# A change to a kernel

A Trainium2 kernel in raw Bass. Each change is traced through the code before it is run; then its result is given, and at the end why.

## The inputs

From the reference program:

~~~python
D_MODEL = 1024
BATCH = 1
SEQ = 256
DEPTH = 2
MEM_LEN = 256
HEAD_DIM = 64
LRU_WIDTH = 256
LRU_BLOCKS = 4
LRU_BLOCK = LRU_WIDTH // LRU_BLOCKS
CONV_WIDTH = 4
LRU_C = 8.0
FOX_HEADS = 8
FOX_WIDTH = FOX_HEADS * HEAD_DIM
RET_HEADS = 4
RET_WIDTH = RET_HEADS * HEAD_DIM
MIX_WIDTH = LRU_WIDTH + FOX_WIDTH + RET_WIDTH
SPLIT_SIZES = (LRU_WIDTH, LRU_WIDTH, FOX_WIDTH, FOX_WIDTH, FOX_WIDTH, FOX_HEADS, RET_WIDTH, RET_WIDTH, RET_WIDTH, RET_WIDTH)
IN_WIDTH = sum(SPLIT_SIZES)
CROSS_HEADS = 4
CROSS_HEAD_DIM = D_MODEL // CROSS_HEADS
D_FF = ((8 * D_MODEL + 3 * 256 - 1) // (3 * 256)) * 256
Q_BLOCK = 128
RET_CHUNK = 128
ROPE_THETA = 10000.0
EPS = 1e-6
NSA_HEADS = 8
NSA_KV_HEADS = 2
CMP_LEN = 32
CMP_STRIDE = 16
CMP_HIDDEN = 256
SLC_LEN = 64
SLC_TOPN = 16
NSA_WINDOW = 512
FORCE_SCORE = 1e4
SB_HEADS = 4
SWA_HEADS = 4
SWA_KV_HEADS = 2
SWA_WINDOW = 128
NUM_BUCKETS = 32
MAX_DISTANCE = 128
N_BIAS_HEADS = NSA_HEADS + SWA_HEADS
D_FF_2 = 2816
NORM_EPS = 1e-6
def setup_inputs(seed=0):
    out = dict(first_inputs(seed))
    for name, value in second_inputs(seed + 1).items():
        if name != "x":
            out[name + "_2"] = value
    return out
def setup_inputs(seed=0):
    import zlib
    import numpy as np
    out = dict(_drawn_inputs(seed))
    spreads = {}
    factors = {'post_mix_g': 2.709,
     'b_rg': 8.0,
     'b_ig': 8.0,
     'pre_cross_g': 3.152,
     'post_cross_g': 2.76,
     'pre_ffn_g': 2.673,
     'post_ffn_g': 3.909,
     'ffn1_norm_2': 8.0,
     'mix_norm_2': 8.0,
     'nsa_q_norm_2': 8.0,
     'nsa_k_norm_2': 8.0,
     'nsa_cmp_k_w1_2': 2.901,
     'nsa_cmp_k_w2_2': 2.865,
     'swa_q_norm_2': 8.0,
     'swa_k_norm_2': 8.0,
     'swa_sinks_2': 42.338,
     'ffn2_norm_2': 8.0}
    for name, (base, spread) in spreads.items():
        noise = np.random.default_rng([zlib.crc32(name.encode()), seed]).standard_normal(out[name].shape)
        drawn = base * np.exp(spread * noise) if base else spread * noise
        out[name] = __import__('jax').numpy.asarray(drawn.astype(out[name].dtype))
    for name, factor in factors.items():
        out[name] = (out[name] * factor).astype(out[name].dtype)
    return out
~~~

## The kernel

This version passes the check below. Parts that the changes do not touch are left out, as marked.

~~~python
from contextlib import ExitStack, contextmanager
import numpy as np
import concourse.bass as bass
from concourse import mybir
F32 = mybir.dt.float32
F32R = mybir.dt.float32r
I32 = mybir.dt.int32
ACT = mybir.ActivationFunctionType
ALU = mybir.AluOpType
AX = mybir.AxisListType
P = 128
D = 1024
KT = D // P
# ... lines 14 to 22 left out
COLS = 256
SLOT = KT * COLS
HK = KT // 2
RING = 4
# ... lines 27 to 32 left out
def columns(**widths):
    at, out = 0, {}
    for name, w in widths.items():
# ... lines 36 to 40 left out
SM2, SM2_W = columns(ffn1=KT, mix=KT, ffn2=KT, nsa_q=1, nsa_k=1, swa_q=1, swa_k=1, sinks=4,
                     cmp_pos=16, w2k=128, w2v=128, w_gate=KT * 24)
SM_W = max(SM1_W, SM2_W)
CON, CON_W = columns(ident=P, blk=P, tri=P, rot=P, causal=S, strict=P, decay=4 * S, strict_add=P, inv_freq=1,
                     late=1, mem_g=KT)
EARLY, EARLY_W = columns(onehot=VEC, nsel=8 * P)
class Counter:
    def __init__(self, loops, name, step=1):
        self.loops, self.name, self.step = loops, name, step
        self.sem = loops.nc.alloc_semaphore(name)
        self.done = 0
        loops.counters.append(self)
    def did(self, instruction):
        instruction.then_inc(self.sem, self.step)
        self.done += self.step
        return self.at(self.done)
    def at(self, value):
        return Mark(self, value, tuple(self.loops.open))
    def now(self):
        return self.at(self.done)
# ... lines 61 to 87 left out
class Loops:
# ... lines 89 to 92 left out
    def run(self, rounds, engines=mybir.ALL_ENGINES):
# ... lines 94 to 107 left out
        for c in self.counters:
            add = c.done - loop.start.get(c.name, 0)
            loop.found[c.name] = add
            c.done = loop.start.get(c.name, 0) + rounds * add
# ... lines 112 to 115 left out
class Engine:
    def __init__(self, loops, eng, name):
        self.eng, self.counter, self.passed = eng, Counter(loops, "steps_" + name), {}
        self.settled = loops.nc.alloc_semaphore("settled_" + name)
        loops.engines.append(self)
    def wait(self, *marks):
        for m in marks:
            if m is None:
                continue
            if isinstance(m, (list, tuple)):
                self.wait(*m)
                continue
            key = (m.counter.name, m.loops)
            if m.value <= self.passed.get(key, 0):
                continue
            self.passed[key] = m.value
            self.eng.wait_ge(m.counter.sem, m.number())
    def did(self, instruction):
        return self.counter.did(instruction)
    def settle(self):
        self.eng.sem_inc(self.settled)
    def now(self):
        return self.counter.now()
def build(nc, A, known, final):
    L = Loops(nc, known, final)
    pe, act, dve, pool = (Engine(L, e, n) for e, n in (
        (nc.tensor, "pe"), (nc.scalar, "act"), (nc.vector, "dve"), (nc.gpsimd, "pool")))
    T, AC, V, G = nc.tensor, nc.scalar, nc.vector, nc.gpsimd
    def sb(name, shape, dt=F32):
        return nc.alloc_sbuf_tensor(name, shape, dt)[tuple(slice(None) for _ in shape)]
    def sb_at(name, shape, dt, offset):
        return nc.alloc_sbuf_tensor_at(name, shape, dt, offset=offset)[tuple(slice(None) for _ in shape)]
# ... lines 148 to 150 left out
    proj = sb_at("proj", [P, 13, 2, COLS], F32, base)
# ... lines 152 to 155 left out
    xc, lru_r, lru_i, lru_a, lru_t, lru_u, lru_h, lru_g = (
# ... lines 157 to 166 left out
    y_hi, y_lo = sb("y_hi", [P, KT, S], F32R), sb("y_lo", [P, KT, S], F32R)
# ... lines 168 to 175 left out
    logit = [sb(f"logit{i}", [P, 2, 512]) for i in range(2)]
    probT = [sb(f"probT{i}", [P, 2, 512]) for i in range(2)]
    stat = sb("stat", [P, 8, 32])
    f8 = act_t[0:8]
    tbl34 = sb("tbl34", [34, 12])
    avg = sb("avg", [P, P])
    eps_t = sb("eps_t", [P, 2])
    kv_c = sb("kv_c", [P, 16 + 2 * HD])
    rows_8 = sb_at("rows_8", [8, 8 * P], F32, base + 45056)
    cos, sin = (sb_at(n, [P, S], F32, base + 45056 + 4096 + at) for n, at in (("cos", 0), ("sin", 1024)))
    onehot = sb_at("onehot", [34, VEC], F32, lru_at[3])
    c_late, c_early = xn, sq.rearrange("p a s -> p (a s)")[:, 0:8 * P].rearrange("p (h s) -> p h s", h=8)
    bank = [nc.alloc_psum_tensor(f"bank{i}", [P, 512], F32)[:, :] for i in range(8)]
    two = lambda b: b.rearrange("p (a s) -> p a s", a=2)
    dense = [two(bank[0]), two(bank[1])]
    acc = [two(bank[i]) for i in range(2, 6)]
    misc = [two(bank[6]), two(bank[7])]
    def c(name):
        return con[:, CON[name]]
    loaded = [Counter(L, f"loaded{r}", 16) for r in range(RING)]
    used = Counter(L, "halves_used")
    hi_done, lo_done = Counter(L, "halves_hi"), Counter(L, "halves_lo")
    stream = A["stream"]
    def load(n, r):
# ... lines 200 to 210 left out
    def split():
        for _ in range(2):
# ... lines 213 to 215 left out
            free = used.at(m - RING + 1) if m >= RING else None
            act.wait(loaded[r].now(), free)
            hi = hi_done.did(AC.activation(w_hi[r], raw[r], ACT.Copy))
            dve.wait(hi, free)
# ... lines 220 to 254 left out
    got_con, got_x, got_small = Counter(L, "got_con", 16), Counter(L, "got_x", 16), Counter(L, "got_small", 16)
    got_mem, got_pos, got_bias = Counter(L, "got_mem", 16), Counter(L, "got_pos", 16), Counter(L, "got_bias", 16)
    con_in = got_con.did(AC.dma_start(con, A["con"]))
    mem_in = got_mem.did(AC.dma_start(xn, A["mem"]))
    x_in = got_x.did(AC.dma_start(x, A["x"]))
    small_next = logit[1].rearrange("p a c -> p (a c)")[:, 0:SM_W]
    def fetch_small(n):
        return got_small.did(G.dma_start(small_next, A["small"][bass.ds(n, 1)].rearrange("o p c -> (o p) c")))
    got_small.did(G.dma_start(small_next, A["small"][0]))
    pos_raw = stat.rearrange("p a b -> p (a b)").bitcast(I32)
    pos_in = got_pos.did(G.dma_start(pos_raw, A["positions"]))
    bias_in = got_bias.did(G.dma_start(tbl34, A["rel_bias"]))
    early_in = got_bias.did(G.dma_start(onehot, A["early"][0:34, EARLY["onehot"]]))
    early_in = got_bias.did(G.dma_start(rows_8, A["early"][0:8, EARLY["nsel"]]))
    ones_set = pool.did(G.memset(ones, 1.0))
    avg_set = pool.did(G.memset(avg, 1.0 / D))
    row_set = pool.did(G.memset(ones_row, 1.0))
    def bias_vectors():
# ... lines 273 to 277 left out
        return wrote_vec.did(G.dma_start(A["skew"].rearrange("(p h v) -> h p v", h=12, v=VEC),
                                         vec_sb.unsqueeze(1).broadcast_to([12, P, VEC])))
    wrote_vec = Counter(L, "wrote_vec", 16)
# ... lines 281 to 283 left out
    pool.did(G.memset(eps_t[:, 0:1], EPS))
    eps_set = pool.did(G.memset(eps_t[:, 1:2], 1.0))
# ... lines 286 to 291 left out
    def sum_squares(src_of, after, adder):
        for b in range(4):
            act.wait(after[b])
            m = act.did(AC.activation(sq[:, pair_of(b), :], src_of(b), ACT.Square))
            if b:
                adder.wait(m)
                m = adder.did(adder.eng.tensor_tensor(sq[:, 0:2, :], sq[:, 0:2, :], sq[:, pair_of(b), :], ALU.add))
# ... lines 299 to 305 left out
    def inverse_root(src, w, ready, bias=eps):
        act.wait(ready)
# ... lines 308 to 310 left out
    def norm_in(gain, hi, lo, update, free):
        load_sqrt()
        updated, his, marks = [], [], []
        act.wait(free)
        dve.wait(free)
# ... lines 316 to 346 left out
    def norm_add(gain, ready, scaled=False):
# ... lines 348 to 350 left out
        ms = mean_square(sum_squares(lambda b: acc[b], ready, dve), misc[0][:, 0, :])
        if scaled:
            dve.wait(m, ms)
            m = dve.did(V.tensor_tensor(root[:, 1, :], misc[0][:, 0, :], root[:, 1, :], ALU.add))
# ... lines 355 to 357 left out
        def update(b):
# ... lines 359 to 363 left out
            return dve.did(V.tensor_tensor(x[:, pair_of(b), :], x[:, pair_of(b), :], sq[:, pair_of(b), :], ALU.add))
        return update
    def split_out(hi, lo, psum, ready):
        act.wait(ready)
# ... lines 368 to 370 left out
    def ffn(gain, update, last_ahead, free=None):
        before = [pe.now(), act.now(), dve.now()]
        fed, summed = norm_in(gain, xn_hi, xn_lo, update, free)
# ... lines 374 to 378 left out
        def silu(got):
            dve.wait(got, dve.now())
# ... lines 381 to 394 left out
        with L.run(FF // COLS - 1) as loop:
# ... lines 396 to 405 left out
        _, last_hidden = hidden(FF // COLS - 1, slot_T(dense[1], xn_hi, xn_lo), act.now())
# ... lines 407 to 418 left out
        with L.run((n - 3) // 2) as loop:
# ... lines 420 to 427 left out
        for ct in range(KT):
# ... lines 429 to 432 left out
            if ct % 2:
                complete.append(used.now() if ct == KT - 1 else pe.did(mm))
        return complete
    def out_projection(hi, lo, ready, first_free, all_ready=None):
        pe.wait(ready, first_free)
        return [slot_T(acc[b], hi, lo, fed=[None, None, all_ready, None]) for b in range(4)]
    mem_g = c("mem_g")
    act.wait(mem_in, eps_set, con_in)
    dve.wait(con_in)
# ... lines 442 to 448 left out
                                               ALU.mult, ALU.mult))
        act.wait(n)
        h = act.did(AC.activation(mem_hi[:, pair_of(b), :], xn[:, pair_of(b), :], ACT.Copy))
        dve.wait(h)
        mem_ready = dve.did(V.tensor_tensor(mem_lo[:, pair_of(b), :], xn[:, pair_of(b), :],
                                            mem_hi[:, pair_of(b), :].bitcast(F32), ALU.subtract))
    TWO_PI = 2 * np.pi
    C1 = 6.28125
    C2 = float((np.array([TWO_PI - C1], np.float32).view(np.uint32) & np.uint32(0xfffff000)).view(np.float32)[0])
# ... lines 458 to 485 stand in the diff
    def out_rows(dst, r, got):
        act.wait(got)
        for rt in range(ST):
            m = act.did(AC.activation(dst[:, rt, :], dense[r][:, rt, :], ACT.Copy, scale=scale_col[:, rt:rt + 1]))
        return m
    def causal_values(out, v_of, pT, first=True, last=True):
        T.matmul(out, v_of(0), pT[:, 0:S], start=first, stop=False, skip_group_check=True)
        return T.matmul(out[:, P:S], v_of(1), pT[:, S:S + P], start=False, stop=last, skip_group_check=True)
    def slot_of(t, n):
# ... lines 495 to 497 left out
    def start_layer():
        dve.wait(got_small.now(), pe.now(), act.now(), pool.now())
        m = dve.did(V.tensor_copy(small, small_next))
        for e in (dve, act, pe, pool):
            e.wait(m, pe.now(), act.now(), pool.now())
    skew_out = bias_vectors()
    split()
    with L.run(DEPTH) as layer:
        l = layer.i
        sm = lambda name: small[:, SM1[name]]
        start_layer()
        free = {0: dve.now(), 1: dve.now()}
        fed, summed = norm_in(sm("pre_mix"), xn_hi, xn_lo, lambda b: x_in, None)
# ... lines 511 to 514 left out
        for r in range(2):
            out_T(proj[:, r, :, :], r, got[r])
        with L.run(3) as loop:
            for r in range(2):
                pe.wait(loop.last(f"out{r}", dve.counter))
                loop.keep(f"out{r}", out_T(slot_of(proj, loop.i * 2 + (2 + r)), r, slot_T(dense[r], xn_hi, xn_lo)))
        pe.wait(dve.now())
        ly_done = out_T(proj[:, 8, :, :], 0, slot_T(dense[0], xn_hi, xn_lo))
        forget = slot_T(dense[1], xn_hi, xn_lo, cts=(0,))
        pe.wait(ly_done)
# ... lines 525 to 530 stand in the diff
        z = dve.did(V.tensor_scalar(f8[:, 0, :], f8[:, 0, :], small[0:8, SM1["fox_b"]], 0.0, ALU.add, ALU.min))
        act.wait(a)
        a = act.did(AC.activation(f8[:, 1, :], f8[:, 1, :], ACT.Exp, scale=-1.0))
        act.wait(a)
        a = act.did(AC.activation(f8[:, 1, :], f8[:, 1, :], ACT.Ln, bias=one[0:8]))
        dve.wait(z, a)
        m = dve.did(V.tensor_tensor(f8[:, 0, :], f8[:, 0, :], f8[:, 1, :], ALU.subtract))
        dve.wait(m)
# ... lines 539 to 548 stand in the diff
            m = pe.did(T.matmul(acc[h % 4][:, 0, :], nsel, f8[:, 1, :], start=True, stop=True))
            dve.wait(m)
            dve.did(V.tensor_tensor(c_late[:, h, :], acc[h % 4][:, 0, :], c("causal"), ALU.add))
            read[h] = dve.did(V.tensor_tensor(c_early[:, h, :], acc[h % 4][:, 0, 0:P], c("causal")[:, P:S], ALU.add))
        pe.wait(v0_done)
        rv_done = out_rows(proj[:, 12, :, :], 0, slot_rows(dense[0], xn_hi, xn_lo))
        pe.wait(v1_done, rv_done, mem_ready)
        free = {0: rv_done, 1: v1_done}
        filled = []
        mem_kv = [proj[:, 9, :, :], probT[0][:, 1, :], probT[1][:, 1, :], logit[0][:, 1, :],
                  proj[:, 7, :, :], proj[:, 8, :, :], xc, lru_r]
        mem_kv = [t if len(t.shape) == 3 else t.rearrange("p (a s) -> p a s", a=2) for t in mem_kv]
        def memory_slot():
            n = len(filled)
            read_memory_slot()
            pe.wait(free[n % 2])
            filled.append((slot_T if n < 4 else slot_rows)(dense[n % 2], mem_hi, mem_lo))
        def read_memory_slot():
            if filled:
                n = len(filled) - 1
                act.wait(filled[n], dve.now())
                free[n % 2] = act.did(AC.activation(mem_kv[n], dense[n % 2], ACT.Copy))
        lx, ly = proj[:, 7, :, :], proj[:, 8, :, :]
        dve.wait(ly_done)
        for ct in range(2):
            w = lambda n: small[:, SM1["conv_w"].start + 2 * n + ct:SM1["conv_w"].start + 2 * n + ct + 1]
            m = dve.did(V.tensor_scalar(xc[:, ct, :], lx[:, ct, :], w(3), sm("conv_b")[:, ct:ct + 1], ALU.mult, ALU.add))
            for n in (2, 1, 0):
                back = 3 - n
                dve.wait(m)
                m = dve.did(V.scalar_tensor_tensor(xc[:, ct, back:S], lx[:, ct, 0:S - back], w(n), xc[:, ct, back:S],
                                                   ALU.mult, ALU.add))
        xc_done = m
        pe.wait(xc_done)
        for dst, name in ((misc[0], "w_rg"), (misc[1], "w_ig")):
            for ct in range(2):
                m = T.matmul(dst[:, ct, :], sm(name)[:, ct * P:(ct + 1) * P], xc[:, ct, :], start=True, stop=True)
        gated = pe.did(m)
        act.wait(gated)
        for dst, src, b in ((lru_r, misc[0], "b_rg"), (lru_i, misc[1], "b_ig")):
            for ct in range(2):
                m = act.did(AC.activation(dst[:, ct, :], src[:, ct, :], ACT.Sigmoid, bias=sm(b)[:, ct:ct + 1]))
        memory_slot()
        st = lambda n, w=2: stat[:, n, 0:w]
        a = act.did(AC.activation(st(0), sm("lam"), ACT.Abs))
# ... lines 594 to 597 left out
        sp0 = dve.did(V.tensor_scalar(st(1), sm("lam"), -1.0, 0.0, ALU.mult, ALU.max))
        dve.wait(sp0, a)
        sp0 = dve.did(V.tensor_tensor(st(1), st(1), st(0), ALU.add))
# ... lines 601 to 612 left out
        m = dve.did(V.scalar_tensor_tensor(lru_u, lru_u, 1.0, lru_t, ALU.add, ALU.mult))
        act.wait(m)
        m = act.did(AC.activation(lru_u, lru_u, ACT.Sqrt))
        g = act.did(AC.activation(lru_g, ly, ACT.Gelu_apprx_tanh))
        m2 = dve.did(V.tensor_tensor(lru_i, lru_i, xc, ALU.mult))
        dve.wait(m, m2)
        m = dve.did(V.tensor_tensor(lru_u, lru_u, lru_i, ALU.mult))
        dve.wait(m)
        for ct in range(2):
            m = dve.did(V.tensor_tensor_scan(lru_h[:, ct, :], lru_a[:, ct, :], lru_u[:, ct, :], 0.0, ALU.mult, ALU.add))
        dve.wait(m, g)
        m = dve.did(V.tensor_tensor(lru_h, lru_h, lru_g, ALU.mult))
        split_out(y_hi[:, 0:2, :], y_lo[:, 0:2, :], lru_h, m)
        memory_slot()
        rq, rk, rg = proj[:, 4, :, :], proj[:, 5, :, :], proj[:, 6, :, :]
        rot_done = []
        for n, src in enumerate((rq, rk)):
            m = pe.did(T.matmul(misc[n].rearrange("p a s -> p (a s)"), c("rot"), src.rearrange("p a s -> p (a s)"),
                                start=True, stop=True))
            dve.wait(m)
            dst = (lru_a, lru_t)[n]
            other = (lru_u, lru_h)[n]
            dve.wait(act.now())
            a1 = dve.did(V.tensor_tensor(dst, src, cos.unsqueeze(1).broadcast_to([P, 2, S]), ALU.mult))
            a2 = dve.did(V.tensor_tensor(other, misc[n], sin.unsqueeze(1).broadcast_to([P, 2, S]), ALU.mult))
            dve.wait(a2)
            rot_done.append(dve.did(V.tensor_tensor(dst, dst, other, ALU.add)))
        def fox_scores(h):
            q, k = proj[head_rows(h), h // 4, (h // 2) % 2, :], proj[head_rows(h), 2 + h // 4, (h // 2) % 2, :]
            out = acc[h % 2].rearrange("p a s -> p (a s)")
            pe.wait(scored.get(h - 2))
# ... lines 644 to 646 left out
        def fox_softmax(h, ready):
# ... lines 648 to 650 left out
            dve.wait(ready, transposed.get(h - 2))
            dve.settle()
            dve.did(V.tensor_tensor_reduce(lg[:, 0:S], src[:, 0:S], c_late[:, h, :], 1.0, LOWEST, ALU.add, ALU.max, s4[:, 0, 0:1]))
            m = dve.did(V.tensor_tensor_reduce(lg[:, S:S + P], src[:, S:S + P], c_early[:, h, :], 1.0, LOWEST,
                                               ALU.add, ALU.max, s4[:, 0, 1:2]))
            scored[h] = m
# ... lines 657 to 668 left out
        def causal_transpose(n, lg, dst_bank, dst, ready, free):
            pe.wait(ready, free)
# ... lines 671 to 674 left out
            act.wait(m, free)
            return act.did(AC.activation(dst[:, 0:384], dst_bank[:, 0:384], ACT.Copy))
        scored, transposed, valued, ysplit, probs, pTs = {}, {}, {}, {}, {}, {}
        dve.wait(skew_out)
        for n in range(8 + 2):
# ... lines 680 to 688 left out
            if n >= 2:
# ... lines 690 to 692 left out
                v = lambda kt: proj[:, 10 + h // 4, kt, (h % 4) * HD:(h % 4 + 1) * HD]
                valued[h] = pe.did(causal_values(o[head_rows(h), :], v, probT[h % 2][:, 0, :]))
                if h % 2:
                    ysplit[h // 2] = split_out(y_hi[:, 2 + h // 2, :], y_lo[:, 2 + h // 2, :], o, valued[h])
# ... lines 697 to 699 left out
        for h in range(4):
# ... lines 701 to 709 left out
            v = lambda kt: proj[:, 12, kt, h * HD:(h + 1) * HD]
# ... lines 711 to 724 left out
        act.wait(m)
        m = act.did(AC.activation(lru_h, yr, ACT.Square))
        pe.wait(m)
        var = pe.did(T.matmul(bank[7], c("blk"), lru_h.rearrange("p a s -> p (a s)"), start=True, stop=True))
        r = inverse_root(bank[7], 512, var)
        memory_slot()
        sg = act.did(AC.activation(lru_g, rg, ACT.Silu))
        dve.wait(r)
        m = dve.did(V.tensor_tensor(yr, yr, rinv, ALU.mult))
        dve.wait(m, sg)
        m = dve.did(V.tensor_tensor(yr, yr, lru_g, ALU.mult))
        ret_done = split_out(y_hi[:, 6:8, :], y_lo[:, 6:8, :], yr, m)
        read_memory_slot()
        got = out_projection(y_hi, y_lo, fox_done, yr_read, ret_done)
        update = norm_add(sm("post_mix"), got)
        fed, summed = norm_in(sm("pre_cross"), xn_hi, xn_lo, update, None)
        for n in range(4):
            pe.wait(free.get(n))
            got = slot_T(dense[n % 2], xn_hi, xn_lo, fed=fed if n == 0 else None)
            if n == 0:
                dve.wait(norm_scale(summed))
            free[n + 2] = out_T(proj[:, n, :, :], n % 2, got)
        pe.wait(free[4], free[5])
        scored, transposed, valued, ysplit, probs, pTs = {}, {}, {}, {}, {}, {}
        for n in range(4 + 2):
            if n < 4:
                h = n
                pe.wait(scored.get(h - 2))
                for rt in range(2):
                    for dt in range(2):
                        m = T.matmul(acc[h % 2][:, rt, :], proj[:, h, dt, rt * P:(rt + 1) * P], mem_kv[h][:, dt, :],
# ... lines 756 to 758 left out
                dve.wait(m, scored.get(h - 2))
# ... lines 760 to 766 left out
                scored[h] = m
# ... lines 768 to 784 left out
            if n >= 2:
# ... lines 786 to 788 left out
                    for kt in range(2):
                        m = T.matmul(misc[h % 2][:, dt, :], mem_kv[4 + h][:, kt, dt * P:(dt + 1) * P],
                                     probT[h % 2][:, 0, kt * S:(kt + 1) * S], start=kt == 0, stop=kt == 1)
                valued[h] = pe.did(m)
                ysplit[h] = split_out(y_hi[:, 2 * h:2 * h + 2, :], y_lo[:, 2 * h:2 * h + 2, :], misc[h % 2], valued[h])
        got = out_projection(y_hi, y_lo, ysplit[3], None)
        pool.wait(got)
        fetch_small(l + 1)
        got = ffn(sm("pre_ffn"), norm_add(sm("post_cross"), got), True)
        update = norm_add(sm("post_ffn"), got, True)
        for b in range(4):
            x_ready = update(b)
    got_table = Counter(L, "got_table", 16)
    pool.wait(skew_out, pe.now())
    by_row = A["skew"][P - 1:P - 1 + P * (12 * VEC - 1)].rearrange("(p v) -> p v", v=12 * VEC - 1)
    got_table.did(G.dma_start(table[:, 0:11, :], by_row[:, 0:11 * VEC].rearrange("p (h v) -> p h v", v=VEC)[:, :, 0:S]))
    table_in = got_table.did(G.dma_start(table[:, 11, :], by_row[:, 11 * VEC:11 * VEC + S]))
    got_y2 = x_ready
    with L.run(DEPTH) as layer:
        l = layer.i
        sm = lambda name: small[:, SM2[name]]
        start_layer()
        wg = sm("w_gate").rearrange("p (k n) -> p k n", k=KT)
        wg_ready = dve.did(V.tensor_tensor(wg, wg, sm("mix").unsqueeze(2).broadcast_to([P, KT, 24]), ALU.mult))
        def half_ffn(gain, update, last_ahead, free=None):
            got = ffn(gain, update, last_ahead, free)
            def add(b):
# ... lines 816 to 818 left out
                return dve.did(V.tensor_tensor(x[:, pair_of(b), :], x[:, pair_of(b), :], sq[:, pair_of(b), :], ALU.add))
            return add
        update = half_ffn(sm("ffn1"), lambda b: None, True)
        fed, summed = norm_in(sm("mix"), xn_hi, xn_lo, update, pe.now())
        free, slots_out = {0: None, 1: None}, {}
        def project(slot, form=slot_T):
            r = slot % 2
            pe.wait(free[r])
            out = out_T if form is slot_T else out_rows
            slots_out[slot] = free[r] = out(proj[:, slot, :, :], r, form(dense[r], xn_hi, xn_lo))
# ... lines 829 to 831 left out
        slots_out[0] = free[0] = out_T(proj[:, 0, :, :], 0, got)
# ... lines 833 to 846 left out
        def squares(tiles, ready):
            n, w = norm_n[0], tiles.shape[1]
            norm_n[0] += 1
            dst = sq[:, 2 * (n % 4):2 * (n % 4) + w, :]
            act.wait(ready, squares_read.get(n - 4))
            return n, act.did(AC.activation(dst, tiles, ACT.Square))
        squares_read, roots_read = {}, {}
        def head_norm(tiles, gain, squared):
            n, m = squared
            w = tiles.shape[1]
            b = bank[4 + n % 2]
            pe.wait(m, roots_read.get(n - 2))
            squares_read[n] = m = pe.did(T.matmul(
                b[:, 0:w * S], c("blk"), sq[:, 2 * (n % 4):2 * (n % 4) + w, :].rearrange("p a s -> p (a s)"),
                start=True, stop=True))
            act.wait(m, root_read[0])
            roots_read[n] = m = act.did(AC.activation(root_f[:, 0:w * S], b[:, 0:w * S], ACT.Sqrt, bias=eps))
            dve.wait(m, root_read[1])
            root_read[0] = m = dve.did(V.reciprocal(rinv_f[:, 0:w * S], root_f[:, 0:w * S]))
            dve.wait(m)
            root_read[1] = dve.did(V.scalar_tensor_tensor(tiles, tiles, gain, rinv[:, 0:w, :], ALU.mult, ALU.mult))
            return root_read[1]
# ... lines 869 to 875 left out
        def cmp_parts(which):
            return [t[:, 2 * which:2 * which + 2, :].rearrange("p a s -> p (a s)")[:, 0:16 * cmp_w]
                    .rearrange("p (t n) -> p t n", n=cmp_w) for t in (y_hi, y_lo)]
        def cmp_blocks(which, ready):
            src = proj[:, 3, which, :]
            dve.wait(ready, parts.get(0))
# ... lines 882 to 889 left out
            for g in range(2):
                pos = small[:, SM2["cmp_pos"]].unsqueeze(2).broadcast_to([P, 16, N_CMP])
                m = dve.did(V.tensor_tensor(blocks[:, :, g * N_CMP:(g + 1) * N_CMP],
                                            blocks[:, :, g * N_CMP:(g + 1) * N_CMP], pos, ALU.add))
            parts[which] = split_out(*cmp_parts(which), blocks, m)
        hid_rows = [logit[0][0:cmp_w, 0, S * n:S * (n + 1)] for n in range(2)]
        def cmp_hidden(which, part):
            out = bank[2][0:cmp_w, 0:COLS]
            pe.wait(parts[which], parts.get(("hid", 0)))
            for half, r in halves():
                for k in range(HK):
                    b = [t[:, part * KT + half * HK + k, :] for t in cmp_parts(which)]
                    mm = products(out, b, tile(r, k, slice(0, COLS)), part == half == k == 0)
                m = used.did(mm)
            if part == 1:
                act.wait(m)
                parts[("hid", which)] = act.did(AC.activation(hid_rows[which], out, ACT.Silu))
# ... lines 907 to 932 left out
        def cmp_k_norm(ready):
            pe.wait(ready)
            m = pe.did(T.matmul(misc[0][:, 1, 0:N_CMP], c("blk"), k_root, start=True, stop=True))
            act.wait(m)
            m = act.did(AC.activation(k_root, misc[0][:, 1, 0:N_CMP], ACT.Sqrt, bias=eps))
            dve.wait(m)
            m = dve.did(V.reciprocal(k_root, k_root))
            dve.wait(m)
            return dve.did(V.scalar_tensor_tensor(kc, kc, sm("nsa_k"), k_root, ALU.mult, ALU.mult))
        m = slots_out[3]
        cmp_blocks(0, m)
        s0, s1, s2 = (squares(proj[:, n, :, :], m) for n in range(3))
        project(4)
        head_norm(proj[:, 0, :, :], sm("nsa_q"), s0)
        project(5)
        cmp_blocks(1, m)
        head_norm(proj[:, 1, :, :], sm("nsa_q"), s1)
        cmp_hidden(0, 0)
        project(6)
        head_norm(proj[:, 2, :, :], sm("nsa_k"), s2)
        cmp_hidden(0, 1)
        s3 = squares(proj[:, 6, :, :], slots_out[6])
        pe.wait(free[1])
        got = swa_kv(dense[1], xn_hi, xn_lo)
        dve.wait(got)
        k7 = dve.did(V.tensor_tensor(proj[:, 7, 0, :], dense[1][:, 0, :], scale, ALU.mult))
        act.wait(got, k7)
        for rt in range(ST):
            m = act.did(AC.activation(proj[:, 7, 1, rt * P:(rt + 1) * P], dense[1][:, 1, rt * P:(rt + 1) * P], ACT.Copy,
                                      scale=scale_col[:, rt:rt + 1]))
        slots_out[7] = free[1] = m
        s4 = squares(proj[:, 7, 0:1, :], slots_out[7])
        head_norm(proj[:, 6, :, :], sm("swa_q"), s3)
        cmp_turn(0)
        cmp_hidden(1, 0)
        k_in = cmp_out(0)
        project(8, slot_rows)
        head_norm(proj[:, 7, 0:1, :], sm("swa_k"), s4)
        cmp_k_norm(k_in)
        cmp_hidden(1, 1)
        gate24 = stat[:, 4:6, 0:24]
        pe.wait(wg_ready)
        pe.wait(roots_read[4])
        for rt in range(2):
            for k in range(KT):
                mm = T.matmul(bank[4][:, rt * 24:(rt + 1) * 24], x[:, k, rt * P:(rt + 1) * P], wg[:, k, :],
                              start=k == 0, stop=k == KT - 1)
        gate_in = pe.did(mm)
        cmp_turn(1)
        project(9, slot_rows)
        cmp_out(1)
        act.wait(gate_in)
# ... lines 985 to 988 left out
        def gate_slot():
            n = next(gate_slots)
            read_gate_slot()
            pe.wait(free[n % 2])
            pending.append((n, slot_T(dense[n % 2], xn_hi, xn_lo)))
        def read_gate_slot():
            if pending:
                n, got = pending.pop()
                free[n % 2] = out_T(gates[:, 2 * n:2 * n + 2, :], n % 2, got)
        CL, CE = slice(384, 384 + N_CMP), slice(384 + N_CMP, 384 + N_CMP + N_CMP0)
        scored, transposed, valued, ysplit, pTs = {}, {}, {}, {}, {}
        for e in (pe, act, dve):
            e.wait(pe.now(), act.now(), dve.now())
        def nsa_scores(h):
            g, t = h // 4, h % 4
            pr = slice(g * HD, (g + 1) * HD)
            q = proj[pr, t // 2, t % 2, :]
            pe.wait(scored.get(h - 1))
            for b in range(2):
                k, out = proj[pr, 2, b, :], bank[2 + b]
# ... lines 1009 to 1016 left out
        def nsa_exps(h, ready):
            lg = logit[h % 2]
            s6 = stat[:, 0:4, 8 * (h % 2):8 * (h % 2) + 6]
            dve.wait(ready, transposed.get(h - 2))
            dve.settle()
            for n, (b, cols, tc) in enumerate(spans):
                m = dve.did(V.tensor_tensor_reduce(lg[:, b, cols], bank[2 + b][:, cols], table[:, h, tc], 1.0, LOWEST,
                                                   ALU.add, ALU.max, s6[:, 0, n:n + 1]))
            scored[h] = m
# ... lines 1026 to 1032 left out
        def nsa_weights(h, ready):
            lg = logit[h % 2]
            s6 = stat[:, 0:4, 8 * (h % 2):8 * (h % 2) + 6]
            dve.wait(ready, gate_ready)
# ... lines 1037 to 1047 left out
        def nsa_transpose(h, ready):
            lg = logit[h % 2]
            pe.wait(ready, pTs.get(h - 1))
# ... lines 1051 to 1064 left out
        def nsa_values(h):
# ... lines 1066 to 1070 left out
            for b in range(2):
                v = lambda kt: proj[:, 8, kt, b * P + g * HD:b * P + (g + 1) * HD]
                causal_values(o, v, probT[h % 2][:, b, :], b == 0, False)
            T.matmul(o[:, 0:P], vc[0:N_CMP0, pr], cp[0:N_CMP0, 0:P], start=False, stop=False, skip_group_check=True)
            valued[h] = pe.did(T.matmul(o[:, P:S], vc[:, pr], cp[:, P:S], start=False, stop=True, skip_group_check=True))
            ysplit[h] = split_out(y_hi[pr, t, :], y_lo[pr, t, :], o, valued[h])
        for n in range(8 + 2):
            if 1 <= n < 9:
                w = nsa_weights(n - 1, e)
            if n < 8:
# ... lines 1081 to 1093 stand in the diff
            e.wait(nsa_end)
        def swa_scores(h):
            g, t = h // 2, h % 2
            pr = slice(g * HD, (g + 1) * HD)
            q, k, out = proj[pr, 6, t, :], proj[pr, 7, 0, :], bank[2]
            pe.wait(scored.get(h - 1))
            T.matmul(out[:, 0:S], q[:, P:S], k, start=True, stop=True)
            return pe.did(T.matmul(out[:, S:S + P], q[:, 0:P], k[:, 0:P], start=True, stop=True))
        def swa_exps(h, ready):
            out, lg, s4 = bank[2], logit[0][:, h % 2, :], stat[:, 0:4, 16 + 4 * (h % 2):18 + 4 * (h % 2)]
            e2 = stat[:, 0, 18 + 4 * (h % 2):20 + 4 * (h % 2)]
            sink = sm("sinks")[:, h:h + 1]
            dve.wait(ready, transposed.get(h - 2))
            dve.settle()
            dve.did(V.tensor_tensor_reduce(lg[:, 0:S], out[:, 0:S], table[:, 8 + h, :], 1.0, LOWEST,
                                           ALU.add, ALU.max, s4[:, 0, 0:1]))
            m = dve.did(V.tensor_tensor_reduce(lg[:, S:S + P], out[:, S:S + P], table[:, 8 + h, P:S], 1.0, LOWEST,
                                               ALU.add, ALU.max, s4[:, 0, 1:2]))
            scored[h] = m
# ... lines 1113 to 1122 left out
        def swa_weights(h, ready):
            lg, s4 = logit[0][:, h % 2, :], stat[:, 0:4, 16 + 4 * (h % 2):18 + 4 * (h % 2)]
            e2 = stat[:, 0, 18 + 4 * (h % 2):20 + 4 * (h % 2)]
            dve.wait(ready)
            m = dve.did(V.tensor_tensor(s4[:, 3, :], s4[:, 2, :], e2, ALU.add))
# ... lines 1128 to 1132 left out
        def swa_transpose(h, ready):
            pe.wait(ready, pTs.get(h - 1))
# ... lines 1135 to 1139 left out
        def swa_values(h):
# ... lines 1141 to 1144 left out
            v = lambda kt: proj[:, 7, 1, kt * P + g * HD:kt * P + (g + 1) * HD]
            valued[h] = pe.did(causal_values(o, v, probT[0][:, h % 2, :]))
            ysplit[h] = split_out(y_hi[pr, 6 + t, :], y_lo[pr, 6 + t, :], o, valued[h])
        zt, spt = logit[1][:, 0, 0:384], logit[1][:, 1, 0:384]
        diagonal = (slice(0, P), slice(S, S + P))
        def sb_scores(h):
            q, k, b = proj[head_rows(h), 4, h // 2, :], proj[head_rows(h), 5, h // 2, :], bank[3]
# ... lines 1152 to 1154 left out
        def sb_softplus(h, ready):
            b = bank[3]
            act.wait(ready, read.get(("w", h - 1)))
# ... lines 1158 to 1165 left out
            m = dve.did(V.scalar_tensor_tensor(spt, zt, 0.0, spt, ALU.max, ALU.add))
# ... lines 1167 to 1170 left out
        def sb_sums(h, ready):
            ab = bank[5]
            pe.wait(ready, read.get(("a", h - 1)))
# ... lines 1174 to 1180 left out
            for cols in diagonal:
                m = dve.did(V.tensor_tensor(zt[:, cols], zt[:, cols], c("strict_add"), ALU.add))
            act.wait(m, read.get(("v", h - 2)))
            read[("w", h)] = act.did(AC.activation(probT[1][:, h % 2, 0:384], zt, ACT.Exp))
        def sb_values(h):
            o = bank[7]
            pe.wait(read[("w", h)], read.get(("y", h // 2 - 1)))
            v = lambda kt: proj[:, 9, kt, h * HD:(h + 1) * HD]
            read[("v", h)] = pe.did(causal_values(o[head_rows(h), 0:S], v, probT[1][:, h % 2, :]))
            if h % 2:
                read[("y", h // 2)] = split_out(y_hi[:, 4 + h // 2, :], y_lo[:, 4 + h // 2, :], o[:, 0:S], read[("v", h)])
        for n in range(4 + 2):
            if 1 <= n < 5:
                w = swa_weights(n - 1, e)
            if n < 4:
# ... lines 1196 to 1201 stand in the diff
                swa_transpose(n - 1, w)
            if n < 4:
                sb_sums(n, sp)
# ... lines 1205 to 1212 stand in the diff
        with L.run(2) as loop:
            for half in range(2):
# ... lines 1215 to 1220 stand in the diff
                            mm = products(up_banks[half][n][:, ct, :], tile(r, k, slice(ct * P, (ct + 1) * P)),
                                          [t[:, part * HK + k, :] for t in (y_hi, y_lo)],
                                          k == (0, 0, 2)[n] and ct == 0)
                    got = used.did(mm)
                act.wait(gates_read if half else loop.last("gates_read1", dve.counter))
                g3 = [act_t, root, rinv]
                for n in range(3):
                    sg = act.did(AC.activation(g3[n], gates[:, bass.ds(b + 8 * n, 2), :], ACT.Sigmoid))
                dve.wait(got, sg, low if half else loop.last("merged1", dve.counter))
# ... lines 1230 to 1234 left out
                m = dve.did(V.tensor_tensor(t3[0], t3[0], t3[1], ALU.add))
                dve.wait(m)
                m = dve.did(V.tensor_tensor(t3[0], t3[0], t3[2], ALU.add))
# ... lines 1238 to 1247 left out
        def add(b):
            dve.wait(got[b])
            return dve.did(V.tensor_tensor(x[:, pair_of(b), :], x[:, pair_of(b), :], acc[b], ALU.add))
        pool.wait(got)
        fetch_small(l + (DEPTH + 1))
        update = half_ffn(sm("ffn2"), add, True, got[3])
        for b in range(4):
            update(b)
    pool.wait(dve.now())
    stored = Counter(L, "stored", 16)
    out_done = stored.did(G.dma_start(A["out"], x))
    pool.wait(out_done)
    return L
def constants():
    out = np.zeros((P, CON_W), np.float32)
    i, j = np.arange(P)[:, None], np.arange(P)[None, :]
# ... lines 1264 to 1266 left out
    rot = np.zeros((P, P), np.float32)
# ... lines 1268 to 1273 left out
    out[:, CON["causal"]] = np.where(P + i - np.arange(S)[None, :] >= 0, 0, BIG)
    out[:, CON["strict"]] = i < j
    out[:, CON["strict_add"]] = np.where(i < j, 0, BIG)
    gamma = 1 - 2.0 ** (-5.0 - np.arange(4))
    diff = j - i
    for h in range(4):
        diag = np.where(diff >= 0, gamma[h] ** np.maximum(diff, 0), 0)
        out[:, CON["decay"]][:, h * S:(h + 1) * S] = np.concatenate([diag, gamma[h] ** (P + diff)], 1) * HD ** -0.5
    half = HD // 2
    out[:, CON["inv_freq"]] = (np.float32(10000.0) ** (-(np.arange(P) % half).astype(np.float32) / half))[:, None]
    out[:, CON["late"]] = (np.arange(P) >= 31)[:, None]
    early = np.zeros((34, EARLY_W), np.float32)
    for h in range(8):
        early[h, EARLY["nsel"].start + h * P:EARLY["nsel"].start + (h + 1) * P] = -1
    dist = S - 1 - np.arange(VEC)
    big = 16 + (np.log(np.maximum(dist, 1).astype(np.float32) / 16) / np.float32(np.log(8)) * 16).astype(np.int32)
    bucket = np.where(np.maximum(dist, 0) < 16, np.maximum(dist, 0), np.minimum(big, 31))
    onehot = early[:, EARLY["onehot"]]
    onehot[bucket, np.arange(VEC)] = 1
# ... lines 1293 to 1295 left out
def lay_out(a):
    def feature_major(t):
        return np.ascontiguousarray(t.reshape(S, KT, P).transpose(2, 1, 0)).reshape(P, KT * S)
    def cols(v):
        return v.reshape(-1, P).T
    def pair(w):
        return w.reshape(-1, P, w.shape[1]).transpose(1, 0, 2).reshape(P, -1)
    stream = np.zeros((2 * (N_SLOTS + 1), P, SLOT // 2), np.float32)
# ... lines 1304 to 1308 left out
    def dense(w):
        for c in range(0, w.shape[1], COLS):
# ... lines 1311 to 1317 left out
    small = np.zeros((2 * DEPTH + 1, P, SM_W), np.float32)
    for l in range(DEPTH):
        w = a["w_in"][l]
        lx, ly, fq, fk, fv, ff, rq, rk, rv, rg = np.split(w, np.cumsum(
            [256, 256, 512, 512, 512, 8, 256, 256, 256, 256])[:-1], axis=1)
        for part in (fq, fk, rq, rk, rg, lx, ly):
            dense(part)
        f = np.zeros((D, COLS), np.float32)
# ... lines 1326 to 1335 left out
        s[:, SM1["conv_w"]] = np.concatenate([cols(a["conv_w"][l, n]) for n in range(4)], 1)
# ... lines 1337 to 1343 left out
    for l in range(DEPTH):
        ffn(a["ffn1_w_gate_2"][l], a["ffn1_w_up_2"][l], a["ffn1_w_down_2"][l])
        w = a["w_in_2"][l]
        (nq, nkc, nvc, nks, nvs, nkw, nvw, ngate, sq, sk, sv, wq, wk, wv, bgate) = np.split(w, np.cumsum(
            [512, 128, 128, 128, 128, 128, 128, 24, 256, 256, 256, 256, 128, 128, 3072])[:-1], axis=1)
        by_group8 = np.concatenate([np.arange(h * HD, (h + 1) * HD) for t in range(4) for h in (t, t + 4)])
        by_group4 = np.concatenate([np.arange(h * HD, (h + 1) * HD) for t in range(2) for h in (t, t + 2)])
        dense(nq[:, by_group8])
        dense(np.concatenate([nks, nkw], 1))
        dense(np.concatenate([nkc, nvc], 1))
        dense(sq)
        dense(sk)
        w1 = {(n, part): a["nsa_cmp_%s_w1_2" % n][l][part * D:(part + 1) * D] for n in "kv" for part in range(2)}
# ... lines 1357 to 1359 left out
        dense(np.concatenate([wk, wv], 1))
        dense(w1["v", 0])
        dense(np.concatenate([nvs, nvw], 1))
# ... lines 1363 to 1365 left out
        up = np.concatenate([a["w_up_nsa_2"][l][by_group8], a["w_up_sb_2"][l], a["w_up_swa_2"][l][by_group4]], 0)
# ... lines 1367 to 1372 left out
        for name, src in (("nsa_q", "nsa_q_norm_2"), ("nsa_k", "nsa_k_norm_2"), ("swa_q", "swa_q_norm_2"),
                          ("swa_k", "swa_k_norm_2")):
            s[:, SM2[name]] = np.concatenate([a[src][l]] * 2)[:, None]
# ... lines 1376 to 1380 left out
    assert at[0] == 2 * N_SLOTS
    con, early = constants()
    con[:, CON["mem_g"]] = cols(a["mem_norm_g"])
    bias = np.zeros((34, 12), np.float32)
    bias[0:32] = a["rel_bias_2"]
    bias[32] = BIG / 8
    bias[33, 8:] = BIG / 8
    return {
        "stream": stream, "x": feature_major(a["x"]), "mem": feature_major(a["mem"]),
        "positions": np.ascontiguousarray(np.broadcast_to(a["positions"].reshape(1, S), (P, S))),
        "rel_bias": bias, "con": con, "early": early, "small": small,
    }
def program(nc, arrays, known, final):
    A = {n: nc.dram_tensor("in_" + n, a.shape, mybir.dt.from_np(a.dtype), kind="ExternalInput").ap()
         for n, a in arrays.items()}
    for n in ("x", "mem"):
        A[n] = A[n].rearrange("p (k s) -> p k s", k=KT)
    A["out"] = nc.dram_tensor("out", (P, KT, S), F32, kind="ExternalOutput").ap()
    A["skew"] = nc.dram_tensor("skew", (P * 12 * VEC,), F32, kind="Internal").ap()
    build(nc, A, known, final)
def kernel(**inputs):
    import concourse.bacc as bacc
    from concourse.bass_utils import run_bass_kernel_spmd
    arrays = lay_out({n: np.asarray(v) for n, v in inputs.items()})
    known = {}
    for final in (False, True):
        nc = bacc.Bacc("TRN2", target_bir_lowering=False, num_devices=1)
        program(nc, arrays, known, final)
    r = run_bass_kernel_spmd(nc, [{"in_" + n: v for n, v in arrays.items()}], core_ids=[0])
    out = r.results[0]["out"].reshape(P, KT, S)
    return np.ascontiguousarray(out.transpose(2, 1, 0)).reshape(1, S, D)
~~~

## The check

Each version is built for the chip and then run in the instruction-level simulator with its race detector on. The run must end, and the outputs must be finite and agree with the reference within bounds. A version can fail by a data race, a semaphore race, a deadlock, NaN or inf, wrong values, a read of memory that it has not written, or a refusal by the build. The simulator fills memory that was never written with NaN and refuses most reads of bytes that still belong to an earlier tile. The race detector takes semaphore waits and drains, with what follows from them, as order. Queue order serves between TensorE's matmuls and transposes, except in the row-tile case below; on another engine it does not order a compute instruction's write after an earlier compute instruction's read, whatever the distance. It also counts as data races, when nothing orders them, two engines on one PSUM bank and 32-partition quadrant, reads included; two matmuls from different row tiles of one tiling mode into one bank and quadrant; and two Pool instructions in which different Q7 cores both read or both write the same 16 partitions, the cores being counted from each operand's start partition. A wait on an engine's compute instruction covers its earlier compute instructions. Most reads of SBUF or PSUM bytes last written under another tensor's name are refused, padding included.

## Change 1, to the kernel above

~~~diff
--- before.py
+++ after.py
@@ -185,6 +185,7 @@
     cos, sin = (sb_at(n, [P, S], F32, base + 45056 + 4096 + at) for n, at in (("cos", 0), ("sin", 1024)))
     onehot = sb_at("onehot", [34, VEC], F32, lru_at[3])
     c_late, c_early = xn, sq.rearrange("p a s -> p (a s)")[:, 0:8 * P].rearrange("p (h s) -> p h s", h=8)
+    print("left", nc.sbuf_bytes_remaining)
     bank = [nc.alloc_psum_tensor(f"bank{i}", [P, 512], F32)[:, :] for i in range(8)]
     two = lambda b: b.rearrange("p (a s) -> p a s", a=2)
     dense = [two(bank[0]), two(bank[1])]
@@ -458,28 +459,35 @@
     C3 = float(TWO_PI - C1 - C2)
     MAGIC = 1.5 * 2.0 ** 23
     posf, ang, turn, red = (probT[1][:, n // 2, (n % 2) * S:(n % 2 + 1) * S] for n in range(4))
-    dve.wait(pos_in)
-    p0 = dve.did(V.tensor_copy(posf, pos_raw))
-    dve.wait(p0)
-    p0 = dve.did(V.tensor_scalar(ang, posf, c("inv_freq"), None, ALU.mult))
-    dve.wait(p0)
+    pool.wait(pos_in)
+    p0 = pool.did(G.tensor_copy(posf, pos_raw))
+    pool.wait(p0)
+    p0 = pool.did(G.tensor_scalar(ang, posf, c("inv_freq"), None, ALU.mult))
+    pool.wait(p0)
     for out, quarter in ((sin, 0.0), (cos, 0.25)):
-        m = dve.did(V.tensor_scalar(turn, ang, 1.0 / TWO_PI, quarter, ALU.mult, ALU.add))
+        m = pool.did(G.tensor_scalar(turn, ang, 1.0 / TWO_PI, quarter, ALU.mult, ALU.add))
         for k in (MAGIC, -MAGIC):
-            dve.wait(m)
-            m = dve.did(V.tensor_scalar(turn, turn, k, None, ALU.add))
-        dve.wait(m)
-        m = dve.did(V.scalar_tensor_tensor(red, turn, -C1, ang, ALU.mult, ALU.add))
+            pool.wait(m)
+            m = pool.did(G.tensor_scalar(turn, turn, k, None, ALU.add))
+        pool.wait(m)
+        m = pool.did(G.scalar_tensor_tensor(red, turn, -C1, ang, ALU.mult, ALU.add))
         for k in (C2, C3):
-            dve.wait(m)
-            m = dve.did(V.scalar_tensor_tensor(red, turn, -k, red, ALU.mult, ALU.add))
-        dve.wait(m)
-        m = dve.did(V.tensor_scalar(red, red, quarter * TWO_PI, float(np.float32(3.1415925)), ALU.add, ALU.min))
-        dve.wait(m)
-        m = dve.did(V.tensor_scalar(red, red, -float(np.float32(3.1415925)), None, ALU.max))
+            pool.wait(m)
+            m = pool.did(G.scalar_tensor_tensor(red, turn, -k, red, ALU.mult, ALU.add))
+        pool.wait(m)
+        m = pool.did(G.tensor_scalar(red, red, quarter * TWO_PI, float(np.float32(3.1415925)), ALU.add, ALU.min))
+        pool.wait(m)
+        m = pool.did(G.tensor_scalar(red, red, -float(np.float32(3.1415925)), None, ALU.max))
         act.wait(m)
         trig = act.did(AC.activation(out, red, ACT.Sin))
-        dve.wait(trig)
+        pool.wait(trig)
+    def tap(name, ap, ready):
+        if name in A:
+            pool.wait(ready)
+            t = Counter(L, "tap_" + name, 16)
+            m = t.did(G.dma_start(A[name], ap))
+            for e in (pe, act, dve, pool):
+                e.wait(m)
     def out_T(dst, r, got):
         dve.wait(got)
         return dve.did(V.tensor_tensor(dst, dense[r], scale_2, ALU.mult))
@@ -525,6 +533,7 @@
         v0_done = out_rows(proj[:, 10, :, :], 0, slot_rows(dense[0], xn_hi, xn_lo))
         dve.wait(forget)
         z = dve.did(V.tensor_tensor(f8[:, 0, :], dense[1][0:8, 0, :], scale[0:8, :], ALU.mult))
+        forget_read = z
         act.wait(z)
         a = act.did(AC.activation(f8[:, 1, :], f8[:, 0, :], ACT.Abs, bias=small[0:8, SM1["fox_b"]]))
         dve.wait(z, a)
@@ -539,10 +548,11 @@
         m = dve.did(V.tensor_tensor_scan(f8[:, 1, :], ones_row, f8[:, 0, :], 0.0, ALU.mult, ALU.add))
         dve.wait(m)
         c_ready = dve.did(V.tensor_scalar(f8[:, 1, :], f8[:, 1, :], 8.0, None, ALU.mult))
-        pe.wait(c_ready)
+        pe.wait(forget_read)
         v1_done = out_rows(proj[:, 11, :, :], 1, slot_rows(dense[1], xn_hi, xn_lo))
         dve.wait(squares_read)
         read = {}
+        pe.wait(c_ready)
         for h in range(8):
             pe.wait(read.get(h - 4))
             nsel = rows_8[:, h * P:(h + 1) * P]
@@ -568,6 +578,7 @@
                 n = len(filled) - 1
                 act.wait(filled[n], dve.now())
                 free[n % 2] = act.did(AC.activation(mem_kv[n], dense[n % 2], ACT.Copy))
+        tap("t_proj", proj[:, 0:9, :, :], rv_done)
         lx, ly = proj[:, 7, :, :], proj[:, 8, :, :]
         dve.wait(ly_done)
         for ct in range(2):
@@ -623,6 +634,7 @@
         dve.wait(m, g)
         m = dve.did(V.tensor_tensor(lru_h, lru_h, lru_g, ALU.mult))
         split_out(y_hi[:, 0:2, :], y_lo[:, 0:2, :], lru_h, m)
+        tap("t_lru", lru_h, m)
         memory_slot()
         rq, rk, rg = proj[:, 4, :, :], proj[:, 5, :, :], proj[:, 6, :, :]
         rot_done = []
@@ -734,6 +746,7 @@
         dve.wait(m, sg)
         m = dve.did(V.tensor_tensor(yr, yr, lru_g, ALU.mult))
         ret_done = split_out(y_hi[:, 6:8, :], y_lo[:, 6:8, :], yr, m)
+        tap("t_y", y_hi.bitcast(F32), ret_done)
         read_memory_slot()
         got = out_projection(y_hi, y_lo, fox_done, yr_read, ret_done)
         update = norm_add(sm("post_mix"), got)
@@ -798,6 +811,7 @@
         update = norm_add(sm("post_ffn"), got, True)
         for b in range(4):
             x_ready = update(b)
+        tap("t_x3", x, x_ready)
     got_table = Counter(L, "got_table", 16)
     pool.wait(skew_out, pe.now())
     by_row = A["skew"][P - 1:P - 1 + P * (12 * VEC - 1)].rearrange("(p v) -> p v", v=12 * VEC - 1)
@@ -1081,13 +1095,12 @@
                 if n == 0:
                     dve.wait(table_in)
                 e = nsa_exps(n, nsa_scores(n))
-            if n < 7:
+            if n not in (0, 6, 9):
                 gate_slot()
             if 1 <= n < 9:
                 nsa_transpose(n - 1, w)
             if n >= 2:
                 nsa_values(n - 2)
-        gate_slot()
         nsa_end = [pe.now(), act.now(), dve.now()]
         scored, transposed, valued, ysplit, pTs, read = {}, {}, {}, {}, {}, {}
         for e in (pe, act, dve):
@@ -1196,6 +1209,7 @@
                 zs = sb_scores(n)
                 e = swa_exps(n, swa_scores(n))
                 sp = sb_softplus(n, zs)
+            if n < 5:
                 gate_slot()
             if 1 <= n < 5:
                 sb_values(n - 1)
@@ -1205,8 +1219,10 @@
             if n >= 2:
                 swa_values(n - 2)
         read_gate_slot()
+        swa_scored = scored[3]
         sb_done = [ysplit[3], read[("y", 1)]]
-        pe.wait(sb_done, act.now(), dve.now())
+        tap("u_y", y_hi.bitcast(F32), sb_done)
+        pe.wait(free[0], free[1], swa_scored, nsa_end)
         for e in (act, dve):
             e.wait(pe.now(), act.now(), dve.now())
         up_banks = [[dense[0], dense[1], acc[0]], acc[1:4]]
@@ -1215,6 +1231,8 @@
                 b = loop.i * 4 + half * 2
                 pe.wait(loop.last(f"up read{half}", dve.counter))
                 for part, r in halves():
+                    if part == 1:
+                        pe.wait(sb_done)
                     for k in range(HK):
                         n = 0 if part == 0 else 1 + k // 2
                         for ct in range(2):
@@ -1390,6 +1408,7 @@
         "positions": np.ascontiguousarray(np.broadcast_to(a["positions"].reshape(1, S), (P, S))),
         "rel_bias": bias, "con": con, "early": early, "small": small,
     }
+TAPS = {}
 def program(nc, arrays, known, final):
     A = {n: nc.dram_tensor("in_" + n, a.shape, mybir.dt.from_np(a.dtype), kind="ExternalInput").ap()
          for n, a in arrays.items()}
@@ -1397,6 +1416,8 @@
         A[n] = A[n].rearrange("p (k s) -> p k s", k=KT)
     A["out"] = nc.dram_tensor("out", (P, KT, S), F32, kind="ExternalOutput").ap()
     A["skew"] = nc.dram_tensor("skew", (P * 12 * VEC,), F32, kind="Internal").ap()
+    for n, shape in TAPS.items():
+        A[n] = nc.dram_tensor(n, shape, F32, kind="ExternalOutput").ap()
     build(nc, A, known, final)
 def kernel(**inputs):
     import concourse.bacc as bacc
~~~

### Trace

1. Hunks in order.
   - h1: a `print` of `nc.sbuf_bytes_remaining`.
   - h2: the cos/sin preamble moves from VectorE to Pool (`probT[1]`, `stat` as `pos_raw`, `c("inv_freq")`); `tap` is added.
   - h3/h4: `forget_read = z`; before the v1 slot TensorE waits `forget_read` instead of `c_ready`, and `c_ready` moves to just before the head loop (bank 1, `f8`).
   - h5 to h8: taps `t_proj`, `t_lru`, `t_y`, `t_x3`.
   - h9/h10: gate slots rescheduled (banks 0 and 1, `gates`).
   - h11: `swa_scored`, tap `u_y`, and a narrower TensorE wait before the merge loop.
   - h12: `pe.wait(sb_done)` at `part == 1`.
   - h13/h14: an empty `TAPS` and a loop over it.

2. Taps. `TAPS = {}` adds no name to `A`, so `if name in A` is false and nothing is issued. The arguments are still evaluated: `proj[:, 0:9, :, :]` has 13 slots to slice from, `y_hi.bitcast(F32)` is an ordinary view, and `m`, `ret_done`, `x_ready`, `sb_done` all exist at their calls. The print allocates nothing. Whether the attribute exists is not shown.

3. Pool preamble, chain. Does each Pool read follow its Pool write? `pool.wait(pos_in)` covers `pos_raw`; `pool.wait(p0)` stands after the copy and after `ang`. For quarter 0.0, `turn` is written, then each of the two MAGIC adds waits `m`; `red` waits `m`; C2, C3, min and max each wait. ScalarE waits `m`, writes `sin`, and `pool.wait(trig)` precedes the second trip. That trip's first write to `turn` follows reads already covered by the waits on C3. Its write to `red` follows the ScalarE read through `trig`. The same holds for `cos`.

4. Operands. All are SBUF, fp32 or int32, so the no-PSUM rule for GpSimd is met. The Trainium skill's GPSIMD reference gives ordinary elementwise work as legal, only slower. It does not list `scalar_tensor_tensor` for that engine, so some risk of a refusal remains. Partitions are 0 to 127 on all operands, so each core stays on its own 16.

5. Is `c("inv_freq")` loaded when Pool reads it? `con_in` comes from the ScalarE queue, while `pos_in` comes from Pool's own DMA and says nothing of it. Before, `dve.wait(con_in)` covered the VectorE read. The printed Pool lines have no direct wait on `con_in`. ScalarE waits `act.wait(mem_in, eps_set, con_in)` before the memory norm, so any later ScalarE mark that Pool waits for would carry it. `sum_squares` has exactly that form: `adder.wait(m)` on a Square, with the adder a parameter. `norm_add` passes `dve`; the memory norm's call is in lines 442 to 448, left out. If its adder is Pool, the order follows; if it is VectorE, this is a race. The parameter would be needless if Pool were never passed, but that does not fix which call passes it. The point stays open.

6. Removed `dve.wait(trig)` and VectorE's own marks. Who on VectorE reads `cos` and `sin`? Only the rotation, behind `dve.wait(act.now())`, a ScalarE count beyond `trig`. Who overwrites `probT[1]` or `stat`? In the printed code only layer work, after `start_layer`, where VectorE waits `pool.now()` and `act.now()` and all engines wait for its mark. The body of `bias_vectors` is not shown. No wait cycle appears: Pool waits `trig`, and ScalarE waits a Pool mark issued earlier.

7. Forget slot. Bank 1 holds the forget logits, whose only printed reader is `z`, on `dense[1][0:8, 0, :]`. `pe.wait(forget_read)` therefore frees bank 1 for v1. The later `z` assignment rebinds the name but not `forget_read`. The head matmuls read `f8[:, 1, :]`, and `pe.wait(c_ready)` still precedes the first of them. Bank 0 for rv keeps `pe.wait(v0_done)`.

8. Gate count. Before: n = 0 to 6 gives 7, one after the loop, four in the second loop, 12 in all. After: n in {1,2,3,4,5,7,8} gives 7, and n = 0 to 4 gives 5, again 12. The merge reads `b + 8 * n` with width 2, so 24 tiles from 12 slots: the counts agree. Stream order stays the same because no other stream slot is printed in these loops.

9. Gate banks. Each slot first calls `read_gate_slot()`, which evacuates the pending one, then `pe.wait(free[n % 2])`. First trip n = 1 in the head loop: `pending` is empty, or holds what lines 985 to 988 left. Middle, n = 6: no slot, so the pending one waits until n = 7. Last, n = 4 in the second loop: the twelfth slot; the later `read_gate_slot()` sets its `free`. The pending slot across `nsa_end` is covered by its own `got` mark in `out_T`.

10. Narrowed wait before the merge. Half 0 part 0 has n = 0 and writes `dense[0]`, bank 0, reading tiles 0 to 3 of `y_hi` and `y_lo`. Those are the NSA heads' tiles `t`; `nsa_end` holds ScalarE and VectorE counts taken after all `nsa_values`. Bank 0's last reader is in `free[0]`. Part 1 writes banks 1 and 2: `free[1]` covers bank 1, and `swa_scored`, the last VectorE reduce on bank 2, covers bank 2.

11. Part 1 reads tiles 4 to 7, written by the sb and swa splits; `pe.wait(sb_done)` sits ahead of its first k. Half 1 then writes banks 3, 4 and 5. TensorE has passed `sb_done` by then, whose chains go softplus, sums, exp, values, split for sb, and transpose, values, split for swa. Those follow the last printed readers of banks 3 and 5; the swa transpose bank is not shown.

12. Is the repeated wait in the loop harmful? On the second round it asks for an outer-layer value already reached, on monotone engine counters. It cannot hang, and no increment from another engine meets it. ScalarE and VectorE still wait on `pe.now()`, `act.now()` and `dve.now()` before writing `act_t`, `root` and `rinv`.

13. Weighing. The schedule changes close on counts and marks. The first fault that could be met is Pool reading `inv_freq` without a printed wait on `con_in`, which would be a data race; whether the left-out memory norm orders it is undecided. The printed form of `sum_squares` gives a ready path for that order. No printed line proves a fault, so a pass is the likelier forecast. The riskiest new access is that Pool read, closed only if `adder.wait(m)` runs with Pool there; next is the early bank 0 write, closed by `pe.wait(free[0], free[1], swa_scored, nsa_end)`.

Verdict before the run: it passes the check (chance of passing: 62 in 100).

### Result

The version was refused by the build.

~~~text
ValueError: I-196: Engine Pool is invalid for TensorScalarPtr instruction. Must be DVE. A scalar_tensor_tensor runs only on the Vector engine (DVE), and the compiler refuses the program. Use nc.vector.scalar_tensor_tensor
  line 1429, in kernel: program(nc, arrays, known, final)
  line 1421, in program: build(nc, A, known, final)
  line 473, in build: m = pool.did(G.scalar_tensor_tensor(red, turn, -C1, ang, ALU.mult, ALU.add))
~~~

## Trying a fix

The message says that Pool is an invalid engine for the instruction that `scalar_tensor_tensor` emits; only VectorE runs it. Its line 473 is the `-C1` step, which h2 moved from `V` to `G`. Trace step 4 left this as a risk. The `-k` step in the C2 and C3 loop is the same slip, never reached. A repair must keep `red = turn * -k + base` while the chain stays on Pool: a `tensor_scalar` product, a wait, then a `tensor_tensor` add. `posf` can hold the product, its last reader, `ang`, being waited for. Handing the steps to VectorE would undo more of the move. The move also dropped VectorE's cover by `dve.wait(con_in)` for `inv_freq`, open in step 5; Pool's first wait gets `con_in` too.

~~~diff
--- before.py
+++ after.py
@@ -460,5 +460,5 @@
     MAGIC = 1.5 * 2.0 ** 23
     posf, ang, turn, red = (probT[1][:, n // 2, (n % 2) * S:(n % 2 + 1) * S] for n in range(4))
-    pool.wait(pos_in)
+    pool.wait(pos_in, con_in)
     p0 = pool.did(G.tensor_copy(posf, pos_raw))
     pool.wait(p0)
@@ -470,9 +470,9 @@
             pool.wait(m)
             m = pool.did(G.tensor_scalar(turn, turn, k, None, ALU.add))
-        pool.wait(m)
-        m = pool.did(G.scalar_tensor_tensor(red, turn, -C1, ang, ALU.mult, ALU.add))
-        for k in (C2, C3):
+        for k, base_angle in ((C1, ang), (C2, red), (C3, red)):
             pool.wait(m)
-            m = pool.did(G.scalar_tensor_tensor(red, turn, -k, red, ALU.mult, ALU.add))
+            m = pool.did(G.tensor_scalar(posf, turn, -k, None, ALU.mult))
+            pool.wait(m)
+            m = pool.did(G.tensor_tensor(red, base_angle, posf, ALU.add))
         pool.wait(m)
         m = pool.did(G.tensor_scalar(red, red, quarter * TWO_PI, float(np.float32(3.1415925)), ALU.add, ALU.min))
~~~

No `scalar_tensor_tensor` is left on Pool, and `tensor_scalar` was already accepted there before line 473. Each product and add waits for its predecessor, so `posf`, `turn` and `red` are ordered; `trig` still guards `red` on the second trip. Rounding should match closely. The `con_in` wait cannot form a cycle. What remains is a fault that the refusal hid, most likely in the narrowed merge wait or the moved gate slots, so a pass is likely but not sure. Chance of passing: 74 in 100.

The patched version passed the check.

The run confirms that the build accepts the product and the sum on Pool, and that the version passes the check; it was not run on a chip. The patch cures the refusal and keeps the chain on Pool. It gives up compactness: six arithmetic instructions and six waits per trip where there were three and three. The `con_in` wait was not tested alone, so its need is not proven.

## Why change 1 failed

The deciding rule comes from the build's message: a `scalar_tensor_tensor` runs only on the Vector engine. It is a rule about the operation and the engine; operands in SBUF and a complete chain of waits do not meet it. Before the change these lines stood on `V`, which is what protected them.

On a chip. The build refuses this version, so no program exists and nothing reaches a chip.

The trace in hindsight. Step 4 stopped short. It left "some risk of a refusal" for `scalar_tensor_tensor`, but did not settle whether Pool accepts that operation. Step 13 went wrong: it dropped that risk, named the `inv_freq` read as the first fault that could be met, and forecast a pass. Every `scalar_tensor_tensor` printed in the kernel before the change is on `V`, and with the engine rule known the two calls on `G` decide the case. A refusal precedes any race.

Step 5's suspicion, Pool reading `c("inv_freq")` with no printed wait on `con_in`, remains undecided for the failing version, since lines 442 to 448 are left out and the simulator did not run it. The patched version does not have it: `pool.wait(pos_in, con_in)` orders the read directly.

Step 2's doubt about `nc.sbuf_bytes_remaining` is settled, as the build passed that line.

To carry over. When instructions move from the Vector engine to Pool, check each operation kind against what Pool accepts, apart from memory and dtype: `tensor_copy`, `tensor_scalar` and `tensor_tensor` were accepted here, `scalar_tensor_tensor` was not. Check too that every input load that the old engine had waited for is still ordered before the new engine's reads.
